# A change to a kernel

A Trainium2 kernel in Tile. Each change is traced through the code before it is run; then its result is given, and at the end why.

## The inputs

From the reference program:

~~~python
D_MODEL = 1024
BATCH = 1
SEQ = 512
DEPTH = 1
N_MEM = 256
RMS_EPS = 1e-6
GN_EPS = 1e-5
ATT_HEADS = 8
ATT_HEAD_DIM = 64
ATT_WIDTH = ATT_HEADS * ATT_HEAD_DIM
ROT_DIM = ATT_HEAD_DIM // 4
ROPE_THETA = 500000.0
DILATED_PATTERNS = ((128, 1), (512, 4), (2048, 16))
RET_HEADS = 4
RET_HEAD_DIM = 128
RET_WIDTH = RET_HEADS * RET_HEAD_DIM
RET_CHUNK = 128
RET_ROPE_THETA = 10000.0
MIX_WIDTH = ATT_WIDTH + RET_WIDTH
IN_PROJ_WIDTH = 3 * ATT_WIDTH + 4 * RET_WIDTH
XATT_HEADS = 4
XATT_HEAD_DIM = D_MODEL // XATT_HEADS
FFN_HIDDEN = -(-(8 * D_MODEL) // (3 * 256)) * 256
GRID_W = 64
CTX_LEN = 256
EPS = 1e-6
N_MOD = 6
GDN_HEADS = 8
GDN_DK = 128
GDN_DV = 128
GDN_CONV = 5
GDN_CHUNK = 64
DT_MIN = 0.001
DT_MAX = 0.1
GDN_QKV_W = GDN_HEADS * (2 * GDN_DK + GDN_DV)
MLA_HEADS = 8
MLA_Q_LORA = 384
MLA_KV_LORA = 256
MLA_NOPE = 128
MLA_ROPE = 64
MLA_V = 128
MLA_QK = MLA_NOPE + MLA_ROPE
Q_BLOCK = 128
ROPE_THETA_2 = 10000.0
ROPE_AXIS = MLA_ROPE // 2
D_FF = 4 * D_MODEL
def setup_inputs(seed=0):
    out = dict(first_inputs(seed))
    for name, value in second_inputs(seed + 1).items():
        if name != "x":
            out[name + "_2"] = value
    return out
def setup_inputs(seed=0):
    import zlib
    import numpy as np
    out = dict(_drawn_inputs(seed))
    spreads = {}
    factors = {'ret_gn_g': 2.725,
     'ctx_2': 5.697,
     'b_mod_2': 7.742,
     'norm_attn_2': 8.0,
     'norm_mlp_2': 8.0,
     'gdn_out_norm_2': 8.0,
     'mla_q_a_norm_2': 8.0,
     'mla_kv_a_norm_2': 8.0,
     'w_uq_2': 2.993,
     'q_norm_2': 8.0,
     'k_norm_2': 8.0}
    for name, (base, spread) in spreads.items():
        noise = np.random.default_rng([zlib.crc32(name.encode()), seed]).standard_normal(out[name].shape)
        drawn = base * np.exp(spread * noise) if base else spread * noise
        out[name] = jnp.asarray(drawn.astype(out[name].dtype))
    for name, factor in factors.items():
        out[name] = (out[name] * factor).astype(out[name].dtype)
    return out
~~~

## The kernel

This version passes the check below. Parts that the changes do not touch are left out, as marked.

~~~python
import math
from contextlib import ExitStack
import numpy as np
import concourse.bass as bass
import concourse.tile as tile
from concourse import mybir
F32 = mybir.dt.float32
F32R = mybir.dt.float32r
BF = mybir.dt.bfloat16
AF = mybir.ActivationFunctionType
OP = mybir.AluOpType
AX = mybir.AxisListType
PSUM = bass.MemoryType.PSUM
P = 128
D = 1024
T = 512
NEG = -1.0e30
PHASE_A = dict(a=((4, 18), (2, 16)))
PHASE_B = dict(a=((3, 15), (2, 8)), w=((3, 4), (2, 7), (1.5, 4), (1, 3)))
PHASE_C = dict(a=((6, 6), (4, 4), (3, 3), (2, 3)), t=((3, 3), (2, 8)))
PHASE_D = dict(a=((4, 21), (2, 20)))
BANKS_A = dict(pt=2, sc=3, fl=1)
BANKS_B = dict(pt=2, sc=4)
BANKS_C = dict(pt=1, sc=3, pa=2)
def constants():
# ... lines 26 to 28 left out
    def tab(rot, theta):
        inv = np.float32(theta) ** (-(np.arange(0, rot, 2, dtype=np.float32) / np.float32(rot)))
        ang = (pos[:, None] * inv[None, :].astype(np.float32)).astype(np.float64)
        return np.cos(ang).astype(np.float32), np.sin(ang).astype(np.float32)
    def tok(a):
        return np.ascontiguousarray(a.reshape(4, 128, -1).transpose(1, 0, 2))
    for nm, rot, theta in (("ropa", 16, 500000.0), ("ropr", 128, 10000.0)):
        co, si = tab(rot, theta)
        c[nm] = tok(np.concatenate([co, co, -si, si], axis=1))
    p = np.arange(128)[:, None]
    m = np.arange(512)[None, :]
# ... lines 40 to 52 left out
    for ps in (t // 64, t % 64):
# ... lines 54 to 63 left out
class Kernel:
    def __init__(self, ctx, tc, ap):
        self.ctx, self.tc, self.nc, self.ap = ctx, tc, tc.nc, ap
        e = ctx.enter_context
        self.const = e(tc.tile_pool(name="const", bufs=1))
        self.wp = e(tc.tile_pool(name="wp", bufs=2))
        self.xt = e(tc.tile_pool(name="xt", bufs=1))
        self.tmp = e(tc.tile_pool(name="tmp", bufs=2))
        self.fill_stack = ExitStack()
        self.fill = self.fill_stack.enter_context(tc.tile_pool(name="fill", bufs=1, side="right"))
        self.xs_stack = ExitStack()
        self.xs = self.xs_stack.enter_context(tc.tile_pool(name="xs", bufs=1))
        self.dram = e(tc.tile_pool(name="dram", bufs=1, space=bass.MemoryType.DRAM))
        self.pg = e(tc.tile_pool(name="pgp", bufs=2, space=PSUM))
        self.psum(**BANKS_A)
        self.wlo_eng = self.nc.vector
        self.steps = None
        self.ident = self.load_const("ident", [128, 128])
        self.mhalf = self.const.tile([128, 8], F32, name="mhalf")
        self.nc.gpsimd.memset(self.mhalf, -0.5)
    def psum(self, **banks):
        if getattr(self, "ps", None) is not None:
            self.ps_stack.close()
        self.ps_stack = ExitStack()
        self.ps = self.ps_stack.enter_context(self.tc.tile_pool(name="ps", bufs=1, space=PSUM, reuse_waits="tile"))
        self.banks = banks
    def bank(self, shape, tag):
        if tag == "pg":
            return self.pg.tile(shape, F32, name=tag)
        return self.ps.tile(shape, F32, name=tag, bufs=self.banks[tag])
    def phase(self, **sizes):
        if getattr(self, "pages", None) is not None:
            self.phase_stack.close()
        self.phase_stack = ExitStack()
        self.pages = None
        if sizes:
            self.pages = self.phase_stack.enter_context(self.tc.tile_pool(name="pages", bufs=1, reuse_waits="tile"))
        self.sizes = {k: sorted(v) for k, v in sizes.items()}
    def page(self, shape, dtype=F32, s="a"):
        n = 4 * math.prod(shape)
        for kib, bufs in self.sizes[s]:
            if n <= kib * 1024:
                tag = f"{s}{int(kib * 1024)}"
                return self.pages.tile([128] + list(shape), dtype, name=tag, tag=tag, bufs=bufs)
        raise ValueError(n)
    def load_const(self, name, shape, page=False):
        t = self.page(shape[1:]) if page else self.const.tile(shape, F32, name=name)
        self.nc.sync.dma_start(t, self.ap[name])
        return t
    def brow(self, src, n=D):
        t = self.page([n])
        a = bass.AP(tensor=src.tensor, offset=src.offset, ap=[[0, 128], [1, n]])
        self.nc.sync.dma_start(t, a)
        return t
    def split(self, hi, lo, src, scale=None):
        nc = self.nc
        if scale is None:
            nc.scalar.activation(hi, src, AF.Copy)
            nc.vector.tensor_tensor(lo, src, hi.bitcast(F32), op=OP.subtract)
        else:
            nc.scalar.activation(hi, src, AF.Copy, scale=scale)
            nc.vector.scalar_tensor_tensor(lo, src, scale, hi.bitcast(F32), op0=OP.mult, op1=OP.subtract)
    def weights(self, w, k0, kt, f0, fn, again=0):
        nc = self.nc
        c0 = fn - again
        out, kg = [], 1024 // fn
        for g in range(0, kt, kg):
            n = min(kg, kt - g)
            r0 = (k0 + g) * 128
            raw = self.wp.tile([128, n, fn], F32, name="wraw", bufs=2)
            src = w[r0:r0 + n * 128].rearrange("(k p) f -> p k f", p=128)
            nc.sync.dma_start(raw[:, :, :c0], src[:, :, f0:f0 + c0])
            if again:
                nc.sync.dma_start(raw[:, :, c0:], src[:, :, f0 + c0 - again:f0 + c0])
            if self.steps is not None:
                next(self.steps, None)
            hi = self.wp.tile([128, n, fn], F32R, name="whi", bufs=2)
            lo = self.wp.tile([128, n, fn], F32R, name="wlo", bufs=2)
            nc.scalar.activation(hi, raw, AF.Copy)
            self.wlo_eng.tensor_tensor(lo, raw, hi.bitcast(F32), op=OP.subtract)
            out += [(hi[:, i], lo[:, i]) for i in range(n)]
        return out
    def mm3(self, out, a, b, start, stop):
        mm = self.nc.tensor.matmul
        mm(out, a[0], b[0], start=start, stop=False)
        mm(out, a[0], b[1], start=False, stop=False)
        mm(out, a[1], b[0], start=False, stop=stop)
    def rstd(self, ss, n, eps, tag="rstd", out=None):
        g = self.nc.gpsimd
        w = ss.shape[1]
        t = self.tmp.tile([128, w], F32, name=tag + "m")
        g.tensor_scalar(t, ss, 1.0 / n, eps, op0=OP.mult, op1=OP.add)
        r = self.tmp.tile([128, w], F32, name=tag) if out is None else out
        g.tensor_tensor(r, t, self.mhalf[:, :w], op=OP.pow)
        return r
    def sumsq(self, src, tag="ss"):
        junk = self.tmp.tile([128, D], BF, name="junk", bufs=1)[:, :src.shape[-1]]
        ss = self.tmp.tile([128, 1], F32, name=tag)
        self.nc.scalar.activation(junk, src, AF.Square, accum_out=ss)
        return ss
    def xT_tiles(self, nk=8, n=T):
        hi = self.xt.tile([128, nk, n], F32R, name="xhi")
        lo = self.xt.tile([128, nk, n], F32R, name="xlo")
        return hi, lo
    def pre(self, i, norm=True):
        A = self.pre_g[:, 8 * i:8 * i + 8]
        XT = self.xT_tiles()
        if norm:
            self.mod_T(self.x, A, None, lambda k: [v[:, k] for v in XT])
        else:
            self.turned(self.x, 0, A, None, lambda k: [v[:, k] for v in XT], ("pt", "sc"))
            self.turned(self.x, 2, A, None, lambda k: [v[:, k] for v in XT], ("pt", "sc"))
            ss = self.const.tile([128, 4], F32, name="ssx", tag=f"ssx{i}")
            for t in range(4):
                junk = self.tmp.tile([128, D], BF, name="junk", bufs=1)
                self.nc.scalar.activation(junk, self.x[t], AF.Square, accum_out=ss[:, t:t + 1])
            self.rx = self.const.tile([128, 4], F32, name="rx", tag=f"rx{i}")
            self.rstd(ss, D, 1e-6, out=self.rx)
        return self.by_k(XT)
    def turned(self, xs, t0, A, B, out, tags):
        nc = self.nc
        for k in range(8):
# ... lines 186 to 194 left out
            if k % 2:
                nc.scalar.activation(f, p2, AF.Identity, scale=A[:, k:k + 1], bias=B[:, k:k + 1])
            else:
                nc.vector.tensor_scalar(f, p2, A[:, k:k + 1], B[:, k:k + 1], op0=OP.mult, op1=OP.add)
            self.split(*to, f)
    def mod_T(self, xs, A, B, out, tags=("pt", "sc")):
        nc = self.nc
        xn = {}
        for t0 in range(0, len(xs), 2):
            for t in (t0, t0 + 1):
                r = self.rstd(self.sumsq(xs[t]), D, 1e-6)
                xn[t] = self.page([D])
                nc.vector.tensor_scalar(xn[t], xs[t], r, None, op0=OP.mult)
            self.turned(xn, t0, A, B, out, tags)
    def proj_tok(self, X, w, f0, nt=4, fn=256, W=None):
        kt = len(X)
        W = W or self.weights(w, 0, kt, f0, fn)
        for t2 in range(nt // 2):
            ps = self.bank([128, 2, fn], "pg")
            for i in range(2):
                t = 2 * t2 + i
                for k in range(kt):
                    a = [v[:, t * 128:t * 128 + 128] for v in X[k]]
                    self.mm3(ps[:, i], a, W[k], k == 0, k == kt - 1)
            yield t2, ps
    def proj_feat(self, X, w, f0, nf=2, n=T, parts=1):
        kt = len(X)
        W = self.weights(w, 0, kt, f0, nf * 128)
        ps = {}
        m = n // parts
        for i in range(parts):
            for f in range(nf):
                if i == 0:
                    ps[f] = self.bank([128, n], "pg")
                for k in range(kt):
                    a = [v[:, f * 128:f * 128 + 128] for v in W[k]]
                    self.mm3(ps[f][:, i * m:i * m + m], a, [v[:, i * m:i * m + m] for v in X[k]], k == 0, k == kt - 1)
                if i == parts - 1:
                    yield f, ps[f]
    def out_proj(self, YT, w, k0, sink):
        kt = len(YT)
        for c in range(4):
            ps = [self.bank([128, 256], ("sc", "pg")[t % 2]) for t in range(4)]
            W = []
            for g in range(0, kt, 4):
                W += self.weights(w, k0 + g, min(4, kt - g), c * 256, 256)
                if c == 3 and g + 4 < kt <= g + 8:
                    continue
                for t in range(4):
                    for i in range(len(W)):
                        k = kt - len(W) + i if g + 4 >= kt else g + i
                        self.mm3(ps[t], [v[:, t * 128:t * 128 + 128] for v in YT[k]], W[i], k == 0, k == kt - 1)
                W = []
            for t in range(4):
                sink(c, t, ps[t])
    def post(self, g, add=None):
        nc = self.nc
        gB = self.brow(g)
        y = add or [self.page([D]) for t in range(4)]
        ss = [self.tmp.tile([128, 4], F32, name=f"yss{t}", bufs=1) for t in range(4)]
        def take(c, t, p):
            cs = slice(c * 256, c * 256 + 256)
            junk = self.tmp.tile([128, 256], BF, name="yjunk", bufs=1)
            if add is None:
                nc.scalar.activation(junk, p, AF.Square, accum_out=ss[t][:, c:c + 1])
                nc.vector.tensor_tensor(y[t][:, cs], p, gB[:, cs], op=OP.mult)
            else:
                a = add[t][:, cs]
                nc.vector.tensor_tensor(a, p, a, op=OP.add)
                nc.scalar.activation(junk, a, AF.Square, accum_out=ss[t][:, c:c + 1])
                nc.gpsimd.tensor_tensor(a, a, gB[:, cs], op=OP.mult)
        def end():
            for t in range(4):
                s1 = self.tmp.tile([128, 1], F32, name="yss")
                nc.vector.tensor_reduce(s1, ss[t], AX.X, OP.add)
                r = self.rstd(s1, D, 1e-6)
                nc.vector.scalar_tensor_tensor(self.x[t], y[t], r, self.x[t], op0=OP.mult, op1=OP.add)
        return take, end
    @staticmethod
    def by_k(XT):
        return [[v[:, k] for v in XT] for k in range(8)]
    def rope(self, v, tab, hn, half):
        nc = self.nc
        n = 2 * half
        for t0 in (0, 2):
            a, b = self.page([2, hn, n]), self.page([2, hn, n])
            vt = v[:, t0:t0 + 2]
            def tb(i, j):
                return tab[:, t0:t0 + 2, None, i:j].to_broadcast([128, 2, hn, j - i])
            nc.vector.tensor_tensor(a, vt[..., :n], tb(0, n), op=OP.mult)
            nc.vector.tensor_tensor(b[..., :half], vt[..., half:n], tb(n, n + half), op=OP.mult)
            nc.vector.tensor_tensor(b[..., half:], vt[..., :half], tb(n + half, 2 * n), op=OP.mult)
            nc.vector.tensor_tensor(vt[..., :n], a, b, op=OP.add)
    def to_feat(self, v, c0):
        pt = self.bank([128, 4, 128], "pt")
        for t in range(4):
            self.nc.tensor.transpose(pt[:, t], v[:, t, c0:c0 + 128], self.ident)
        r = self.page([512], F32R), self.page([512], F32R)
        self.split(r[0], r[1], pt.rearrange("p a b -> p (a b)"))
        return r
    def mixer(self):
        nc, ap = self.nc, self.ap
        w = ap["w_in"][0]
        W0 = self.weights(w, 0, 8, 0, 256)
        for t in (2, 3):
            nc.sync.dma_start(self.x[t], ap["x"][0, t * 128:t * 128 + 128])
        XT = self.pre(0, False)
        rx = self.rx
        y = [self.page([D]) for t in range(4)]
        def proj(f0, func=AF.Copy, W=None):
            o = self.page([4, 256])
            for t2, ps in self.proj_tok(XT, w, f0, W=W):
                for i in range(2):
                    t = 2 * t2 + i
                    nc.scalar.activation(o[:, t], ps[:, i], func, scale=rx[:, t:t + 1])
            return o
        def dilated(q, k, v, h0):
            for h in range(4):
# ... lines 313 to 317 left out
                den = self.tmp.tile([128, 4], F32, name="aden")
                for i in range(4):
# ... lines 320 to 322 left out
                    a = max(n, 256)
                    self.mm3(sc[:, :a], [v_[rows, i * 128:i * 128 + 128] for v_ in qT], [v_[rows, :a] for v_ in kT], True, True)
                    pr = self.page([512])
                    mx = self.tmp.tile([128, 1], F32, name="amx")
                    nc.vector.tensor_tensor_reduce(pr[:, :n], sc[:, :n], cmask[:, c0:], 1.0, NEG, OP.add, OP.max, accum_out=mx)
                    nm = self.tmp.tile([128, 1], F32, name="anm")
                    nc.vector.tensor_scalar(nm, mx, -0.125, None, op0=OP.mult)
                    nc.scalar.activation(pr[:, :n], pr[:, :n], AF.Exp, bias=nm, scale=0.125)
                    nc.vector.tensor_tensor_reduce(pr[:, :n], pr[:, :n], cnt[:, c0:], 1.0, 0.0, OP.mult, OP.add, accum_out=den[:, i:i + 1])
                    pt = self.bank([128, 4, 128], "pt")
# ... lines 333 to 338 left out
                rd = self.tmp.tile([128, 4], F32, name="ard")
                nc.vector.reciprocal(rd, den)
                sq = self.page([4, 64])
                ss = self.tmp.tile([128, 4], F32, name="ass")
# ... lines 343 to 348 left out
                for t in range(4):
                    nc.gpsimd.tensor_scalar(y[t][:, g * 64:g * 64 + 64], ya[:, t], r[:, t:t + 1], None, op0=OP.mult)
        def retention(q, k, v, c, dec2, rg):
            for hh in range(2):
# ... lines 353 to 368 left out
                mv = self.tmp.tile([128, 4, 2], F32, name="rmv")
                for t in range(4):
                    bs = self.tmp.tile([128, 6], F32, name="rbs")
                    nc.vector.bn_stats(bs, po[:, t])
                    nc.vector.bn_aggr(mv[:, t], bs)
                va = self.tmp.tile([128, 4], F32, name="rva")
                nc.gpsimd.tensor_scalar(va, mv[:, :, 1], 1e-5, None, op0=OP.add)
                r = self.tmp.tile([128, 4], F32, name="rr")
# ... lines 377 to 381 left out
        for c in range(2):
            q, k, v = (proj(f0 + c * 256, W=W0 if f0 + c == 0 else None) for f0 in (0, 512, 1024))
            if c == 0:
# ... lines 385 to 388 left out
                MT = self.memory_T()
# ... lines 390 to 407 left out
        YT = self.xT_tiles()
# ... lines 409 to 416 left out
    def memory_T(self):
        nc, ap = self.nc, self.ap
        gB = self.brow(ap["mem_norm_g"])
        MT = [self.xs.tile([128, 4, 256], F32R, name=f"x{t}") for t in range(4)]
# ... lines 421 to 431 left out
    def memory(self, M):
        ap = self.ap
        w = ap["w_kv_mem"][0]
        K, V = [], []
        for h in range(4):
            W = self.weights(w, 0, 8, h * 256, 256)
# ... lines 438 to 444 left out
        for h in range(4):
            W = self.weights(w, 0, 8, D + h * 256, 256)
            vp = self.page([2, 2, 256], F32R)
            for t in range(2):
                ps = self.bank([128, 256], "pg")
                for k in range(8):
                    self.mm3(ps, [v[:, t * 128:t * 128 + 128] for v in M[k]], W[k], k == 0, k == 7)
                self.split(vp[:, 0, t], vp[:, 1, t], ps)
            V.append(vp)
        return K, V
    def cross(self):
        nc, ap = self.nc, self.ap
        K, V = self.memkv
        XT = self.pre(1, False)
        rs, nrs = (self.const.tile([128, 4], F32, name=nm) for nm in ("rxs", "nrxs"))
        nc.gpsimd.tensor_scalar(rs, self.rx, 1.0 / 16, None, op0=OP.mult)
        nc.gpsimd.tensor_scalar(nrs, self.rx, -1.0 / 16, None, op0=OP.mult)
        OT = []
        def queries(h):
            q = [self.page([2, 512], F32R) for _ in range(2)]
            for f, ps in self.proj_feat(XT, ap["w_q_mem"][0], h * 256, parts=1 + (h == 0)):
                self.split(q[0][:, f], q[1][:, f], ps)
            return q
        def attend(h, q):
            pT = [self.page([2, 512], F32R) for _ in range(2)]
            pts = [self.bank([128, 4, 128], "pt") for _ in range(2)]
            for t2 in range(2):
                sc = self.bank([128, 2, 256], "sc")
                for i in range(2):
                    t = 2 * t2 + i
                    for d in range(2):
                        self.mm3(sc[:, i], [v[:, d, t * 128:t * 128 + 128] for v in q], [K[h][:, j, d] for j in range(2)], d == 0, d == 1)
                mx = self.tmp.tile([128, 2], F32, name="xmx")
                nc.vector.tensor_reduce(mx, sc, AX.X, OP.max)
                nm = self.tmp.tile([128, 2], F32, name="xnm")
                nc.vector.tensor_tensor(nm, mx, nrs[:, 2 * t2:2 * t2 + 2], op=OP.mult)
                p = self.page([2, 256])
                l = self.tmp.tile([128, 2], F32, name="xl")
                for i in range(2):
                    nc.scalar.activation(p[:, i], sc[:, i], AF.Exp, bias=nm[:, i:i + 1], scale=rs[:, 2 * t2 + i:2 * t2 + i + 1], accum_out=l[:, i:i + 1])
                rl = self.tmp.tile([128, 2], F32, name="xrl")
                nc.vector.reciprocal(rl, l)
# ... lines 487 to 492 left out
            for d in range(2):
                op = self.page([2, 512], F32R)
                o = [op[:, 0], op[:, 1]]
                ps = self.bank([128, 512], "pg")
                for m in range(2):
                    self.mm3(ps, [V[h][:, j, m, d * 128:d * 128 + 128] for j in range(2)], [v[:, m] for v in pT], m == 0, m == 1)
                self.split(o[0], o[1], ps)
                OT.append(o)
# ... lines 501 to 508 left out
    def swiglu(self):
        nc, ap = self.nc, self.ap
        XT = self.pre(2)
        w, wd = ap["w_gate_up"][0], ap["w_down"][0]
        y = [self.page([D]) for _ in range(4)]
        def hidden(f0, nf):
            out, sg = [], []
            for f, ps in self.proj_feat(XT, w, f0 * 128, nf, parts=1 + (f0 == 0)):
                g = self.page([512])
                nc.scalar.activation(g, ps, AF.Silu)
                sg.append(g)
            for f, ps in self.proj_feat(XT, w, 2816 + f0 * 128, nf):
                nc.vector.tensor_tensor(sg[f], sg[f], ps, op=OP.mult)
                h = self.page([2, 512], F32R)
                self.split(h[:, 0], h[:, 1], sg[f])
                out.append([h[:, 0], h[:, 1]])
            return out
        def keep(c, t, p):
            nc.scalar.activation(y[t][:, c * 256:c * 256 + 256], p, AF.Copy)
        H = []
        for f in range(0, 12, 2):
            H += hidden(f, 2)
        self.prepare()
        self.out_proj(H, wd, 0, keep)
        H = []
        for f in range(12, 22, 2):
            H += hidden(f, 2)
        take, end = self.post(ap["post_ffn_g"], y)
        self.out_proj(H, wd, 12, take)
        end()
    def dbg(self, name, t):
        if name in self.ap:
            self.nc.sync.dma_start(self.ap[name], t)
    def rows_T(self, srcs, tag, func=None, eng=None, pool=None):
        nc = self.nc
        n = sum(k for _, k in srcs)
        r = (pool or self.tmp).tile([128, 128], F32, name="rows" + (tag if pool else "r"), bufs=1)[:n]
# ... lines 546 to 551 left out
        pt = self.bank([128, n], "pt")
        nc.tensor.transpose(pt, r, self.ident[:n, :n])
        return pt
    def cols(self, srcs, tag, pool=None, eng=None):
        pt = self.rows_T(srcs, tag, None, eng, pool)
        c = (pool or self.const).tile([128, pt.shape[1]], F32, name=tag)
        self.nc.vector.tensor_copy(c, pt)
        return c
    def modulation_inputs(self):
        nc, ap = self.nc, self.ap
        pt = self.rows_T([(ap["c_2"], 8), (ap["c_ctx_2"], 8)], "crow", AF.Silu, nc.scalar, self.fill)
        cs = self.fill.tile([128, 8, 32], F32, name="cs")
        nc.gpsimd.memset(cs, 0.0)
        nc.vector.tensor_copy(cs[:, :, :2], pt.rearrange("p (v k) -> p k v", v=2))
        bm = self.cols([(ap["b_mod_2"], 48)], "bmod", self.fill, nc.scalar)
        self.mod_in = cs, bm
    def modulation(self):
        nc, ap = self.nc, self.ap
        cs, bm = self.mod_in
        mods = self.mods = self.const.tile([128, 48, 2], F32, name="mods")
        w = ap["w_mod_2"][0]
        self.modrow = {}
        bank = {}
        def products(j, k, raw):
# ... lines 576 to 578 left out
            for q in range(4):
                nc.tensor.matmul(ps[32 * q:32 * q + 32], cs[:, k], raw[:, 256 * q:256 * q + 256], start=k == 0, stop=k == 7, tile_position=(0, 32 * q))
            if k < 7:
                return
            m = self.fill.tile([128, 256], F32, name="fm")
# ... lines 584 to 591 left out
            if j in (2, 5):
                pr = self.bank([8, 128], "fl")
                nc.tensor.transpose(pr, mods[:, 8 * j:8 * j + 8, 0], self.ident)
                r = self.fill.tile([8, 128], F32, name="fr")
                nc.vector.tensor_copy(r, pr)
                d = self.modrow[j] = self.dram.tile([8, 128], F32, name=f"modrow{j}")
                nc.scalar.dma_start(d, r)
        todo = []
        for j in range(6):
            for k in range(8):
                raw = self.fill.tile([128, 1024], F32, name="fraw", bufs=3)
                nc.sync.dma_start(raw, w[k * 128:k * 128 + 128, j * 1024:j * 1024 + 1024])
                todo.append((j, k, raw))
                if len(todo) > 2:
                    products(*todo.pop(0))
                yield
        for t in todo:
            products(*t)
    def gain_shift(self, g, sh, sc, v, tag):
        a = self.const.tile([128, 8], F32, name=tag)
        self.nc.vector.scalar_tensor_tensor(a, self.mods[:, sc * 8:sc * 8 + 8, v], 1.0, g, op0=OP.add, op1=OP.mult)
        return a, self.mods[:, sh * 8:sh * 8 + 8, v]
    def prepare(self):
# ... lines 615 to 618 left out
        self.hc = self.hc_stack.enter_context(self.tc.tile_pool(name="hc", bufs=1, side="right", reuse_waits="tile"))
        def cols(srcs, tag):
            return self.cols([(ap[nm], n) for nm, n in srcs], tag, None, nc.scalar)
        norms = cols([("norm_attn_2", 8), ("norm_mlp_2", 8)], "norms")
        self.gsx = self.gain_shift(norms[:, :8], 0, 1, 0, "gsx")
        self.gsm = self.gain_shift(norms[:, 8:], 3, 4, 0, "gsm")
        gsc = self.gain_shift(norms[:, :8], 0, 1, 1, "gsc")
        HC = [self.hc.tile([128, 4, 256], F32R, name="hc", tag=f"hc{i}") for i in range(4)]
        ctx = []
        for t in range(2):
            c = self.page([D])
            nc.scalar.dma_start(c, ap["ctx_2"][0, t * 128:t * 128 + 128])
            ctx.append(c)
        self.mod_T(ctx, *gsc, lambda k: [HC[2 * (k // 4) + i][:, k % 4] for i in range(2)])
        self.HC = [[HC[2 * (k // 4) + i][:, k % 4] for i in range(2)] for k in range(8)]
        self.convw = cols([("conv_qkv_2", 120)], "convw")
        self.onw = cols([("gdn_out_norm_2", 1)], "onw")
        self.qan = cols([("mla_q_a_norm_2", 3)], "qan")
        self.kvan = cols([("mla_kv_a_norm_2", 2)], "kvan")
        self.gains = [cols([(nm, 1)], nm[:2]) for nm in ("q_norm_2", "k_norm_2")]
        con = self.const
        self.sel = con.tile([64, 16], F32R, name="sel16")
        s0 = self.tmp.tile([64, 16], F32, name="sel0", bufs=1)
        nc.scalar.dma_start(s0, ap["sel16"])
        nc.scalar.activation(self.sel, s0, AF.Copy)
        self.ones = con.tile([128, 1], F32, name="ones")
        nc.gpsimd.memset(self.ones, 1.0)
        self.idb = con.tile([128, 128], BF, name="idb")
        nc.vector.tensor_copy(self.idb, self.ident)
        tri = self.page([3, 128])
        nc.scalar.dma_start(tri, ap["tri"])
        self.msk = con.tile([128, 2, 128], BF, name="gmask")
        nc.vector.tensor_scalar(self.msk, tri[:, :2], -1.0, -NEG, op0=OP.add, op1=OP.mult)
    def second(self):
        nc, ap = self.nc, self.ap
        HC = self.HC
        XT = self.xT_tiles()
        xd = self.dram.tile([T, D], F32, name="xd")
        self.store_x(xd)
        self.mod_T(self.x, *self.gsx, lambda k: [XT[i][:, k] for i in range(2)])
        H = self.by_k(XT)
        self.phase()
        self.xs_stack.close()
        self.hb_stack = ExitStack()
        self.hb = self.hb_stack.enter_context(self.tc.tile_pool(name="hb", bufs=1, side="right", reuse_waits="tile"))
        self.wlo_eng = nc.gpsimd
        self.phase(**PHASE_B)
        w = ap["w_in_2"][0]
        GD = self.dram.tile([8, 128, 512], F32, name="gd")
        def gates(j, take):
            for f in range(4):
                for i, ps in self.proj_feat(H, w, 4832 + 1024 * j + f * 256):
                    p = self.page([512])
                    nc.scalar.activation(p, ps, AF.Sigmoid)
                    take(2 * f + i, p)
        def tail():
            self.latent = self.mla_latent(H, HC, w)
            gates(0, lambda i, p: nc.scalar.dma_start(GD[i], p))
        OD = self.gdn(H, HC, w, tail)
        self.wlo_eng = nc.vector
        self.psum(**BANKS_C)
        self.phase(**PHASE_C)
        MD = self.mla(*self.latent)
        SM = {}
# ... lines 683 to 688 left out
        def branch(src, wb, gate):
            X = []
# ... lines 691 to 703 left out
        def gate0(i):
            p = self.page([512])
            nc.sync.dma_start(p, GD[i])
            return p
        A = branch(OD, "w_branch_gdn_2", gate0)
        B = branch(MD, "w_branch_mla_2", SM.__getitem__)
        Y = []
        for p, q in zip(A, B):
            nc.gpsimd.tensor_tensor(p, p, q, op=OP.add)
            y = self.page([2, 512], F32R)
            self.split(y[:, 0], y[:, 1], p)
            Y.append([y[:, 0], y[:, 1]])
        self.load_x(xd)
        def residual(m):
            mB = self.brow(self.modrow[m])
            def sink(c, t, ps):
                cs = slice(c * 256, c * 256 + 256)
                u = self.page([256])
                nc.vector.tensor_tensor(u, ps, mB[:, cs], op=OP.mult)
                nc.gpsimd.tensor_tensor(self.x[t][:, cs], self.x[t][:, cs], u, op=OP.add)
            return sink
        self.out_proj(Y, ap["w_out_2"][0], 0, residual(2))
        XT = self.xT_tiles()
        self.mod_T(self.x, *self.gsm, lambda k: [XT[i][:, k] for i in range(2)])
        H = self.by_k(XT)
        sink = residual(5)
        k0 = 0
        for n in (12, 12, 8):
            R = []
            for f in range(k0, k0 + n, 2):
                for _, ps in self.proj_feat(H, ap["w_mlp_in_2"][0], f * 128, parts=1 + (f == 0)):
                    p = self.page([512])
# ... lines 736 to 739 left out
                    R.append([y[:, 0], y[:, 1]])
            self.out_proj(R, ap["w_mlp_out_2"][0], k0, sink)
            k0 += n
    def rope2(self, v, tab, n):
        nc = self.nc
        a, b = self.page([n, 64]), self.page([n, 64])
        v4, b4 = (x.rearrange("p t (s h i) -> p t s h i", s=2, h=2) for x in (v, b))
        si = tab[:, :, 64:].rearrange("p t (s h i) -> p t s h i", s=2, h=2)
        nc.vector.tensor_tensor(a, v, tab[:, :, :64], op=OP.mult)
        for h in range(2):
            nc.vector.tensor_tensor(b4[:, :, :, h], v4[:, :, :, 1 - h], si[:, :, :, h], op=OP.mult)
        nc.vector.tensor_tensor(v, a, b, op=OP.add)
    def mla_latent(self, H, HC, w):
# ... lines 753 to 756 left out
        rot = con.tile([128, 64], F32, name="rotg")
        nm = ap["k_norm_2"]
        nc.sync.dma_start(rot, bass.AP(tensor=nm.tensor, offset=nm.offset + 128, ap=[[0, 128], [1, 64]]))
        ropx = con.tile([128, 4, 128], F32, name="ropx")
        nc.sync.dma_start(ropx, ap["ropx"])
        Z = [self.page([704]) for _ in range(6)]
        for f0, fn in ((0, 256), (256, 256), (512, 192)):
            W = self.weights(w, 0, 8, 4128 + f0, fn)
# ... lines 765 to 768 left out
        kr = con.tile([128, 6, 64], F32, name="kr")
        ssr = con.tile([128, 6], F32, name="ssr")
        CQ = [con.tile([128, 2, 512], F32R, name="cq", tag=f"inv{k}") for k in range(3)]
        CKV = [[self.hc.tile([128, 768], F32R, name="ckv", tag=f"hc{2 * k + i}") for i in range(2)] for k in range(2)]
        for t in range(6):
# ... lines 774 to 779 left out
            junk = self.tmp.tile([128, D], BF, name="junk", bufs=1)
# ... lines 781 to 795 left out
        ropq = con.tile([128, 512], F32, name="ropq", tag="ropx")
        nc.scalar.dma_start(ropq, ap["ropq"])
        gq = con.tile([128, 1], F32, name="gq")
        nm = ap["q_norm_2"]
# ... lines 800 to 803 left out
    def mla(self, CQ, CKV, kr, ssr, ropq):
        nc, ap = self.nc, self.ap
        act, dve, mm = nc.scalar.activation, nc.vector, nc.tensor.matmul
        gq, gk = self.gains
        MD = self.dram.tile([8, 128, 512], F32, name="md")
# ... lines 809 to 813 left out
        KR = self.page([2, 768], F32R)
# ... lines 815 to 820 left out
        def roots(parts, n, extra, eps, tag):
            pq = self.bank([128, n], "pt")
            for t in range(n):
                for i, v in enumerate(parts):
                    d = v.shape[0]
                    mm(pq[:, t:t + 1], v[:, t * 128:t * 128 + 128], self.ones[:d], start=i == 0, stop=i == len(parts) - 1)
            ss = self.tmp.tile([128, n], F32, name=tag + "s")
            if extra is None:
                dve.tensor_copy(ss, pq)
            else:
                dve.tensor_tensor(ss, pq, extra, op=OP.add)
            return self.rstd(ss, *eps, tag)
        VP, WP = {}, {}
        def inputs(h):
            if h % 2 == 0:
                WP[0] = self.weights(ap["w_ukv_2"][0], 0, 2, h * 256, 512)
            W = self.weights(ap["w_uq_2"][0], 0, 3, h * 192, 256, 64)
# ... lines 838 to 840 left out
            QN = self.page([2, 512], F32R)
# ... lines 842 to 851 left out
            QR = self.page([2, 512], F32R)
            self.split(QR[:, 0], QR[:, 1], f)
            rq = roots([sqn, sqr[:64]], 4, None, (1, 192e-6), "mq")
            nrq = self.tmp.tile([128, 4], F32, name="mnq")
            nc.gpsimd.tensor_scalar(nrq, rq, -1.0, None, op0=OP.mult)
            KT = self.page([2, 768], F32R)
# ... lines 858 to 886 left out
        def attend(h, QN, QR, rq, nrq, KT, rkB):
            V = VP.pop(h)
            o = self.page([512], s="t")
            for t2 in range(2):
                p2 = []
                for i in range(2):
                    t = 2 * t2 + i
                    ts = slice(t * 128, t * 128 + 128)
                    m2 = self.tmp.tile([128, 2], F32, name="mm2", bufs=4)
# ... lines 896 to 902 left out
                    nm = self.tmp.tile([128, 1], F32, name="mnm", bufs=4)
                    dve.scalar_tensor_tensor(nm, m2[:, 0:1], m2[:, 1:2], nrq[:, t:t + 1], op0=OP.max, op1=OP.mult)
                    l = self.tmp.tile([128, 1], F32, name="ml2", bufs=4)
                    act(p, p, AF.Exp, bias=nm, scale=rq[:, t:t + 1], accum_out=l)
                    rl = self.tmp.tile([128, 1], F32, name="mrl", bufs=4)
# ... lines 908 to 910 left out
                PT = []
# ... lines 912 to 924 left out
        for h in range(8):
            nxt = inputs(h + 1) if h < 7 else None
            attend(h, *inp)
            inp = nxt
        return MD
    def gdn_gates(self, H, HC, w):
        nc, ap = self.nc, self.ap
        W = self.weights(w, 0, 8, 4096, 32)
        lg = self.page([768])
        for X, n, o in ((HC, 256, 0), (H, 512, 256)):
            ps = self.bank([32, n], "pg")
            for k in range(8):
                self.mm3(ps, W[k], X[k], k == 0, k == 7)
            nc.scalar.activation(lg[:32, o:o + n], ps, AF.Copy)
        pt = self.bank([128, 6, 32], "pt")
        for t in range(6):
            nc.tensor.transpose(pt[:, t], lg[:32, t * 128:t * 128 + 128], self.ident[:32, :32])
        par = self.tmp.tile([128, 2, 16], F32, name="gpar", bufs=1)
        for i, nm in enumerate(("gdn_dt_bias_2", "gdn_a_log_2")):
            nc.sync.dma_start(par[:, i], bass.AP(tensor=ap[nm].tensor, offset=ap[nm].offset, ap=[[0, 128], [1, 16]]))
        C = [128, 6, 16]
        def bc(a):
            return a[:, None, :].to_broadcast(C)
        def new(n):
            return self.const.tile(C, F32, name=n)
# ... lines 950 to 956 left out
        nc.scalar.activation(yy, yy, AF.Ln, bias=1.0)
        nc.vector.scalar_tensor_tensor(lb, xx[:, :, :16], 0.0, lb, op0=OP.min, op1=OP.subtract)
        nc.vector.scalar_tensor_tensor(x, x, 0.0, yy[:, :, 16:], op0=OP.max, op1=OP.add)
        nc.scalar.activation(par[:, 1], par[:, 1], AF.Exp)
        nc.vector.scalar_tensor_tensor(x, x, -1.0, bc(par[:, 1]), op0=OP.mult, op1=OP.mult)
        tri = self.load_const("tri", [128, 3, 128], True)
        pc = self.bank([128, 4, 6, 8], "pg")
        nc.tensor.matmul(pc[:, 0], tri[:, 0], x[:, :, :8], start=True, stop=True)
        nc.tensor.matmul(pc[:, 1], tri[:, 1], x[:, :, 8:], start=True, stop=True)
        for d in range(2):
            nc.tensor.matmul(pc[:, 2 + d], tri[:, 2], x[:, :, 8 * d:8 * d + 8], start=True, stop=True)
        gp = self.page([6, 64])
        nc.gpsimd.memset(gp, 0.0)
        for d in range(2):
            sl = slice(8 * d, 8 * d + 8)
# ... lines 972 to 980 left out
        rg = self.const.tile([64, 768], F32R, name="rg")
# ... lines 982 to 991 left out
    def gdn(self, H, HC, w, tail):
        nc, ap = self.nc, self.ap
        mm, act, dve = nc.tensor.matmul, nc.scalar.activation, nc.vector
        con = self.const
        sel, cw, onw, ones, idb, msk = self.sel, self.convw, self.onw, self.ones, self.idb, self.msk
        X, L, Y = (self.hb.tile([128, 32, 32], F32, name="inv", tag=f"inv{k}") for k in range(3))
        tm = [con.tile([128, 136], F32, name=f"invt{v}") for v in range(2)]
        nc.gpsimd.memset(X, 0.0)
        def conv(ps, tile):
            raw, acc = (self.page([sum(p.shape[1] for p in ps)]) for _ in range(2))
            o = 0
            for p in reversed(ps):
                n = p.shape[1]
                act(raw[:, o:o + n], p, AF.Copy)
                act(acc[:, o:o + n], p, AF.Copy, scale=cw[:, 48 + tile:49 + tile])
                for i in (0, 1, 3, 4):
                    wi = cw[:, 24 * i + tile:24 * i + tile + 1]
                    a, b = max(0, 2 - i), min(n, n + 2 - i)
                    y = acc[:, o + a:o + b]
                    v = raw[:, o + a + i - 2:o + b + i - 2]
                    dve.scalar_tensor_tensor(y, v, wi, y, op0=OP.mult, op1=OP.add)
                o += n
            act(acc, acc, AF.Silu)
            return acc, raw
        def product(W, X, f, n, tag):
            ps = self.bank([128, n], tag)
            for k in range(8):
                self.mm3(ps, [v[:, f * 128:f * 128 + 128] for v in W[k]], X[k], k == 0, k == 7)
            return ps
        def ahead(f0):
            W = self.weights(w, 0, 8, f0, 256)
            return W, [product(W, HC, f, 256, "sc") for f in range(2)]
        def feat(f0, both, first=None):
            W, pc = first or (None, None)
            W = W or self.weights(w, 0, 8, f0, 256)
            for f in range(2):
                r = [product(W, H, f, 512, "pg")]
                if both:
                    r.append(pc[f] if pc else product(W, HC, f, 256, "pg"))
                yield r
        def turn(src, dst, n=6):
            for a, m in ((0, min(n, 4)), (4, n - 4)):
                if m > 0:
                    pt = self.bank([128, m, 128], "pt")
                    for t in range(m):
                        nc.tensor.transpose(pt[:, t], src[:, (a + t) * 128:(a + t) * 128 + 128], self.ident)
                    act(dst[:, a:a + m], pt, AF.Copy)
        OD = self.dram.tile([8, 128, 512], F32, name="od")
        def inputs(pair):
            h0 = 2 * pair
            qT, sq_, kT, ktok, vtok = [], [], [], [], []
            fk = fv = None
            if pair == 0:
                fv = None, ahead(2048)[1]
                fk = ahead(1024)
            kc = [conv(ps, 8 + h0 + f) for f, ps in enumerate(feat(1024 + pair * 256, True, fk))]
            r = []
            for c, raw in kc:
                kt = self.page([6, 128])
                turn(c, kt)
                ss = self.tmp.tile([128, 6], F32, name="kss")
                for t in range(6):
                    act(raw[:, t * 128:t * 128 + 128], kt[:, t], AF.Square, accum_out=ss[:, t:t + 1])
                r.append(self.rstd(ss, 1, 1e-6, "krs"))
                ktok.append(kt)
            qc = [conv(ps, h0 + f) for f, ps in enumerate(feat(pair * 256, False))]
            for f in range(2):
                kt = ktok[f]
                dve.tensor_tensor(kt, kt, r[f][:, :, None].to_broadcast([128, 6, 128]), op=OP.mult)
                kT.append(self.page([6, 128]))
                turn(kt.rearrange("p a b -> p (a b)"), kT[f])
            vc = [conv(ps, 16 + h0 + f) for f, ps in enumerate(feat(2048 + pair * 256, True, fv))]
            for q, sq in qc:
                qT.append(q)
                act(sq, q, AF.Square)
                pq = self.bank([128, 4], "pt")
                for t in range(4):
                    mm(pq[:, t:t + 1], sq[:, t * 128:t * 128 + 128], ones, start=True, stop=True)
                s1 = self.tmp.tile([128, 4], F32, name="qss")
                dve.tensor_copy(s1, pq)
# ... lines 1072 to 1077 left out
        def states(pair, qT, sq_, kT, ktok, vtok):
# ... lines 1079 to 1081 left out
            def blk(b):
                return slice(32 * b, 32 * b + 32)
            E, M = {}, {}
            for h in range(2):
                pg = [self.bank([128, n, 128], "sc") for n in (2, 4)]
                pk = self.bank([128, 4, 128], "sc")
                for c in range(6):
                    k = kT[h][:, c]
                    mm(pg[c >= 2][:, c - 2 * (c >= 2)], k, k, start=True, stop=True)
                    if c >= 2:
                        mm(pk[:, c - 2], k, qT[h][:, (c - 2) * 128:(c - 1) * 128], start=True, stop=True)
                for d in range(2):
                    i = d * 8 + h0 + h
                    ec, e = self.page([2, 128], s="w"), self.page([4, 128], s="w")
                    for a, n in ((0, 2), (2, 4)):
                        pe = self.bank([128, n, 128], "sc" if a else "pt")
                        pf = pe.rearrange("p a b -> p (a b)")
                        mm(pf, sel[:, i:i + 1].to_broadcast([64, 128]), g["rows"][:, a * 128:(a + n) * 128], start=True, stop=False)
                        mm(pe, idb, msk[:, d, None, :].to_broadcast([128, n, 128]), start=False, stop=True)
                        for c in range(n):
                            act((e if a else ec)[:, c], pe[:, c], AF.Exp, bias=g["nb"][:, a + c, i:i + 1])
                    m = self.page([6, 128], s="w")
                    dve.tensor_tensor(m[:, :2], ec, pg[0], op=OP.mult)
                    dve.tensor_tensor(m[:, 2:], e, pg[1], op=OP.mult)
                    dve.tensor_tensor(e, e, pk, op=OP.mult)
                    for b in range(4):
                        xb, mb = X[blk(b), lane[h, d]], m[blk(b), :, blk(b)]
                        if d == 0:
                            act(xb, mb, AF.Copy)
                        else:
                            dve.transpose(xb, mb)
                    E[h, d], M[h, d] = e, m
            dve.transpose(L, X.rearrange("p n i -> p i n"))
            nc.gpsimd.memset(Y, 0.0)
            nc.gpsimd.memset(Y.rearrange("p a b -> p (a b)")[:, ::33], 1.0)
            for j in range(31):
                n = 31 - j
                vs = [(v, (j + 2 - v) // 2, slice(v, j + 1, 2)) for v in range(min(2, j + 1))]
                for v, w, b in vs:
                    t_ = tm[v][:, :n * w].rearrange("p (a b) -> p a b", a=n)
# ... lines 1122 to 1180 left out
            S = self.page([4, 128], s="w")
            O = [self.page([4, 128], s="w") for h in range(2)]
            for s in range(6):
# ... lines 1184 to 1196 left out
                for h in range(2):
                    for d, c, i, St in st[h]:
                        r[h, d] = vtok[h][:, c]
                        if s:
                            r[h, d] = self.hb.tile([128, 128], F32, name="gr", bufs=4)
                            dve.scalar_tensor_tensor(r[h, d], kv[h][:, d, 0], g["negc"][:, c, i:i + 1], vtok[h][:, c], op0=OP.mult, op1=OP.add)
                        if s >= 2:
                            u[h, d] = self.hb.tile([128, 128], F32, name="gou", bufs=4)
# ... lines 1205 to 1208 left out
                for h in range(2):
                    for d, c, i, St in st[h]:
                        if s < 5:
                            vd[h, d] = self.hb.tile([128, 128], F32, name="gvd", bufs=4)
                            dve.tensor_scalar(vd[h, d], kv[h][:, d, 0], g["bd"][:, c, i:i + 1], None, op0=OP.mult)
                        if s >= 2:
                            vn[h, d] = self.hb.tile([128, 128], F32, name="gvn", bufs=4)
# ... lines 1216 to 1239 left out
        def output(pair, O, sq_):
# ... lines 1241 to 1246 left out
            for h in range(2):
                o = O[h]
                t4 = [self.tmp.tile([128, 4], F32, name=f"on{j}") for j in range(3)]
                for t in range(4):
                    junk = self.tmp.tile([128, D], BF, name="junk", bufs=1)[:, :128]
# ... lines 1252 to 1266 left out
        for pair in range(4):
            O = states(pair, *inp)
# ... lines 1269 to 1275 left out
    def load_x(self, src, pages=True, eng=None):
        self.x = [self.page([D]) if pages else self.xs.tile([128, D], F32, name=f"x{t}") for t in range(4)]
        for t in range(4):
            (eng or self.nc.sync).dma_start(self.x[t], src[t * 128:t * 128 + 128])
    def store_x(self, dst):
        for t in range(4):
            self.nc.scalar.dma_start(dst[t * 128:t * 128 + 128], self.x[t])
def build(ctx, tc, ap, stages=("mixer",)):
    ctx.enter_context(tc.manual_schedule(engines={mybir.EngineType.SP}))
    K = Kernel(ctx, tc, ap)
    K.phase(**PHASE_A)
    K.pre_g = K.cols([(ap[nm], 8) for nm in ("pre_mix_g", "pre_mem_g", "pre_ffn_g")], "preg")
    K.x = [K.xs.tile([128, D], F32, name=f"x{t}") for t in range(4)]
# ... lines 1289 to 1299 left out
_INS = [
# ... lines 1301 to 1306 left out
_STAGES = ("mixer", "cross", "swiglu", "second")
def kernel(**inputs):
# ... lines 1309 to 1316 left out
    for name, a in arrays.items():
        ap[name.split("_", 1)[1]] = nc.dram_tensor(name, a.shape, mybir.dt.from_np(a.dtype), kind="ExternalInput").ap()
    ap["out"] = nc.dram_tensor("out_0_dram", (1, T, D), F32, kind="ExternalOutput").ap()
# ... lines 1320 to 1324 left out
~~~

## The check

Each version is built for the chip and then run in the instruction-level simulator with its race detector on. The run must end, and the outputs must be finite and agree with the reference within bounds. A version can fail by a data race, a semaphore race, a deadlock, NaN or inf, wrong values, a read of memory that it has not written, or a refusal by the build. The simulator fills memory that was never written with NaN and refuses most reads of bytes that still belong to an earlier tile. Tile gives a tile its slot at its first write; tiles of one tag take their slots in the order in which the code first writes them, while other ready work may be reordered; a deadlock over slots is found when the kernel is built.

## Change 1, to the kernel above

~~~diff
--- before.py
+++ after.py
@@ -123,7 +123,7 @@
         else:
             nc.scalar.activation(hi, src, AF.Copy, scale=scale)
             nc.vector.scalar_tensor_tensor(lo, src, scale, hi.bitcast(F32), op0=OP.mult, op1=OP.subtract)
-    def weights(self, w, k0, kt, f0, fn, again=0):
+    def weights(self, w, k0, kt, f0, fn, again=0, kept=False):
         nc = self.nc
         c0 = fn - again
         out, kg = [], 1024 // fn
@@ -137,8 +137,10 @@
                 nc.sync.dma_start(raw[:, :, c0:], src[:, :, f0 + c0 - again:f0 + c0])
             if self.steps is not None:
                 next(self.steps, None)
-            hi = self.wp.tile([128, n, fn], F32R, name="whi", bufs=2)
-            lo = self.wp.tile([128, n, fn], F32R, name="wlo", bufs=2)
+            if kept:
+                hi, lo = (self.page([n, fn], F32R) for _ in range(2))
+            else:
+                hi, lo = (self.wp.tile([128, n, fn], F32R, name=nm, bufs=2) for nm in ("whi", "wlo"))
             nc.scalar.activation(hi, raw, AF.Copy)
             self.wlo_eng.tensor_tensor(lo, raw, hi.bitcast(F32), op=OP.subtract)
             out += [(hi[:, i], lo[:, i]) for i in range(n)]
@@ -231,6 +233,11 @@
                     self.mm3(ps[f][:, i * m:i * m + m], a, [v[:, i * m:i * m + m] for v in X[k]], k == 0, k == kt - 1)
                 if i == parts - 1:
                     yield f, ps[f]
+    def product(self, W, X, f, n, tag):
+        ps = self.bank([128, n], tag)
+        for k in range(8):
+            self.mm3(ps, [v[:, f * 128:f * 128 + 128] for v in W[k]], X[k], k == 0, k == 7)
+        return ps
     def out_proj(self, YT, w, k0, sink):
         kt = len(YT)
         for c in range(4):
@@ -262,7 +269,7 @@
                 a = add[t][:, cs]
                 nc.vector.tensor_tensor(a, p, a, op=OP.add)
                 nc.scalar.activation(junk, a, AF.Square, accum_out=ss[t][:, c:c + 1])
-                nc.gpsimd.tensor_tensor(a, a, gB[:, cs], op=OP.mult)
+                (nc.vector if c == 3 else nc.gpsimd).tensor_tensor(a, a, gB[:, cs], op=OP.mult)
         def end():
             for t in range(4):
                 s1 = self.tmp.tile([128, 1], F32, name="yss")
@@ -533,6 +540,7 @@
         H = []
         for f in range(12, 22, 2):
             H += hidden(f, 2)
+        self.early = self.weights(ap["w_in_2"][0], 0, 8, 2048, 256, kept=True)
         take, end = self.post(ap["post_ffn_g"], y)
         self.out_proj(H, wd, 12, take)
         end()
@@ -654,14 +662,14 @@
         HC = self.HC
         XT = self.xT_tiles()
         xd = self.dram.tile([T, D], F32, name="xd")
-        self.store_x(xd)
         self.mod_T(self.x, *self.gsx, lambda k: [XT[i][:, k] for i in range(2)])
         H = self.by_k(XT)
+        self.store_x(xd)
+        self.early = [self.product(self.early, HC, f, 256, "sc") for f in range(2)]
         self.phase()
         self.xs_stack.close()
         self.hb_stack = ExitStack()
         self.hb = self.hb_stack.enter_context(self.tc.tile_pool(name="hb", bufs=1, side="right", reuse_waits="tile"))
-        self.wlo_eng = nc.gpsimd
         self.phase(**PHASE_B)
         w = ap["w_in_2"][0]
         GD = self.dram.tile([8, 128, 512], F32, name="gd")
@@ -1013,11 +1021,7 @@
                 o += n
             act(acc, acc, AF.Silu)
             return acc, raw
-        def product(W, X, f, n, tag):
-            ps = self.bank([128, n], tag)
-            for k in range(8):
-                self.mm3(ps, [v[:, f * 128:f * 128 + 128] for v in W[k]], X[k], k == 0, k == 7)
-            return ps
+        product = self.product
         def ahead(f0):
             W = self.weights(w, 0, 8, f0, 256)
             return W, [product(W, HC, f, 256, "sc") for f in range(2)]
@@ -1042,8 +1046,9 @@
             qT, sq_, kT, ktok, vtok = [], [], [], [], []
             fk = fv = None
             if pair == 0:
-                fv = None, ahead(2048)[1]
+                fv = None, self.early
                 fk = ahead(1024)
+                self.wlo_eng = nc.gpsimd
             kc = [conv(ps, 8 + h0 + f) for f, ps in enumerate(feat(1024 + pair * 256, True, fk))]
             r = []
             for c, raw in kc:
~~~

### Trace

**Step 1. The hunks, in order.**
1. `weights` gains `kept=False`.
2. With `kept`, `hi` and `lo` come from `self.page([n, fn], F32R)` instead of the `wp` tags `whi`/`wlo`; otherwise the two `wp` tiles are made as before.
3. `product` becomes a method: one bank of the given tag, eight `mm3` calls.
4. In `post.take`, the gain multiplication of column block `c == 3` moves from GpSimd to the vector engine.
5. `swiglu` calls `self.weights(..., 2048, 256, kept=True)` after the second batch of `hidden`, before `post`.
6. `second`: `store_x(xd)` moves after `mod_T`; two `sc` products with `HC` are made before `self.phase()`; the `wlo_eng` assignment is removed.
7. `gdn`: the local `product` becomes an alias of the method.
8. `gdn.inputs`: `fv` takes `self.early`; the `ahead(2048)` call goes; `wlo_eng = nc.gpsimd` is set after `ahead(1024)`.

**Step 2. Which pages the kept weights take.** With `fn=256`, `kg = 1024 // 256 = 4`. For `kt=8` the loop runs at g=0 and g=4, each with n=4. Each trip asks for two pages of `[4, 256]`: `n = 4 * 1024 = 4096` bytes. `PHASE_A = dict(a=((4, 18), (2, 16)))` is sorted to (2,16), (4,18); 4096 does not fit 2048, so the tag is `a4096` with 18 slots. Four slots of `a4096` are taken: hi and lo for g=0, hi and lo for g=4. Their last readers are the matmuls of `self.product(self.early, HC, f, 256, "sc")` in `second`. So they stay held through the rest of `swiglu`.

**Step 3. What else holds `a4096` at that point?** The phase is still A on the printed lines: `second` is the first printed place that replaces it, with `self.phase()` and then PHASE_B. Part of `build` and `prepare` is left out.
- `y = [self.page([D]) for _ in range(4)]`: 4 × 1024 × 4 = 4096 bytes each, so 4 slots. They are first written by `keep` in the first `out_proj`, and read last in `end()`.
- `h = self.page([2, 512], F32R)`: 4096 bytes. The first batch of 12 is read last by the first `out_proj`. The second batch, `range(12, 22, 2)`, makes five calls with two each: 10 slots, read last by the second `out_proj`.
- `g = self.page([512])` is 2048 bytes and belongs to the other tag.
- `self.x` is in `xs`, the transposed input in `xt`, `HC` in `hc`; none of them uses the tag.

First half: 4 + 12 = 16 of 18, which fits. Second half before `early`: 4 + 10 = 14. After `early`: 14 + 4 = 18. The tag is full.

**Step 4. Who asks next?** `take, end = self.post(ap["post_ffn_g"], y)` starts with `gB = self.brow(g)`. `brow` does `t = self.page([n])` with n=1024: 4096 bytes, tag `a4096` again. It is the nineteenth live tile. Without the hunk it was the fifteenth. Since tiles of one tag are first written in code order, `gB` comes after the four kept tiles and cannot overtake them. Its write is `self.nc.sync.dma_start(t, a)`, so that DMA must wait until one of the 18 is released.

**Step 5. Can one of the 18 be released while that DMA waits?** Each group in turn.
- The y pages: `end()` reads `y[t]` after `take` has multiplied by `gB[:, cs]`. That needs `gB` itself. No release.
- The kept pages: read by `product` in `second`, into `sc` banks. These `sc` tiles are first written after the `sc` tiles of the second `out_proj` (`("sc", "pg")[t % 2]`) and of `mod_T`, which reads `self.x` after `end()`. So they too stand behind `gB`.
- The ten `h` pages: the second `out_proj` reads every `YT[k]` in each of c=0..3. kt=10, so the groups are g=0, 4, 8. For c=0 every group is multiplied at once. At c=3, g=4, the test `8 < 10 <= 12` holds, so those weights wait for g=8. The earliest release is `YT[0..3]`, after c=3, g=0, t=3. That needs the weights of c=0, 1, 2 and of c=3's first group.

Those weights arrive by `nc.sync.dma_start(raw[:, :, :c0], ...)` in `weights`, with `self.wp` holding two `wraw` slots. So the question is whether they can be issued before the `gB` DMA.

**Step 6. The order on the SP queue.** `build` opens with `ctx.enter_context(tc.manual_schedule(engines={mybir.EngineType.SP}))`: SP is excepted from the automatic reordering and runs as written. `gB` is loaded inside `post`, called before `self.out_proj(H, wd, 12, take)`. So every `wd` load of that projection stands behind the `gB` DMA. The Trainium skill says on DMA that a semaphore wait happens on the issuing sequencer before dispatch, so a waiting `gB` load holds SP there. The first `wraw` of c=0 is never loaded, no matmul of the projection runs, no `h` page is freed, and the `gB` load waits on the `h` pages. The circle is closed.

**Step 7. Could the two-slot `wraw` let some work through first?** The early weights use two `wraw` tiles, converted into pages 15 to 18; their loads precede `gB`. No `wd` load of the second projection precedes it. A look for an accidental free slot: the first batch of `h` is already free, and was counted so; `prepare`'s `ctx` and normalised pages are read by its `mod_T`, and were not counted either. The minimum of live tiles is already 19. The printed lines leave no slack.

**Step 8. The remaining places.** The vector multiplication for c=3 reads and writes SBUF fp32, legal for that engine; `end()` reads the same bytes afterwards through tracked tiles. `store_x` now reads `self.x` after `mod_T`, which does not write it, and before `xs_stack.close()`. `self.early` is rebound from weights to banks only after the comprehension has read the list. `feat` with `first=(None, banks)` loads `W` itself, as before. `wlo_eng` stays vector for one more `weights` call; both engines reach the SBUF operands. The two held `sc` banks plus two from `ahead(1024)` make 4, the count in BANKS_B; where that bank set is opened is left out.

**Step 9. Forecast.** One fault stands out: 19 simultaneously live tiles of a tag with 18 slots, whose nineteenth write is an SP load ahead of the loads that would free a slot. It does not depend on timing, because tag order and SP order are both fixed. Tile finds slot deadlocks when it builds, so the kernel is expected to stop there, before any numbers exist. What would weaken this is an SP schedule freer than `manual_schedule` indicates.

Verdict before the run: it deadlocks (chance of passing: 6 in 100).

### Result

The version deadlocked.

~~~text
DeadlockException: Deadlock detected!
Tile a4096_8430 (needed by I-8431, InstDMACopy from kernel.py::116) is waiting for a slot of tag 'a4096' (without tag= or offset=, a tile's tag is its name) of pool 'pages' (bufs=18); all of that tag's slots are held by a4096_6039, a4096_6040, a4096_6041, a4096_6042, a4096_7842, a4096_7871, a4096_7978, a4096_8007, a4096_8114, a4096_8143, a4096_8250, a4096_8279, a4096_8386, a4096_8415, a4096_8420, a4096_8421, a4096_8426, a4096_8427.
If the tiles on a line above must be live at the same time, raise bufs= for their tag or give some of them another tag.
  line 1325, in kernel: with tile.TileContext(nc) as tc, ExitStack() as ctx:
~~~

## Trying a fix

Step 4 found it: a4096_8430 is the `gB` page. The list holds four y pages (6039 to 6042), ten h pages (7842 to 8415) and four kept pages (8420 to 8427). The kept pages must be requested after the projection's loads, which free the h pages.

~~~diff
--- before.py
+++ after.py
@@ -541,7 +541,7 @@
         for f in range(12, 22, 2):
             H += hidden(f, 2)
-        self.early = self.weights(ap["w_in_2"][0], 0, 8, 2048, 256, kept=True)
         take, end = self.post(ap["post_ffn_g"], y)
         self.out_proj(H, wd, 12, take)
+        self.early = self.weights(ap["w_in_2"][0], 0, 8, 2048, 256, kept=True)
         end()
     def dbg(self, name, t):
~~~

During the projection 4 y, 10 h and 1 `gB` page make 15 of 18. Three kept pages fit at once, and the fourth waits for an h page whose last read needs no later load. Before `end()` the two `wraw` tiles drain through the same conversions. In `second`, 4 kept and 4 normalised pages fit. The remaining risk is the two `sc` banks held across left-out lines until `gdn.inputs`; nothing printed exceeds four there. Chance of passing: 88 in 100.

The patched version passed the check.

The patched version passed the simulator check; it was not run on a chip. The patch cures the fault and keeps the early product. It gives up requesting the kept weights ahead of the projection. "must be requested after the projection's loads" is too strong: a nineteenth slot or another tag would also meet the message, space permitting. Those loads also free no pages themselves; the matmuls they feed do.

## Why change 1 failed

The rule comes from the message and the code: tiles live at once may not outnumber `bufs`, unless a holder can end without anything that must wait for the blocked write, whether by queue order, by its data or by the order of a tag. Here the sync queue is left in written order by `manual_schedule(engines={mybir.EngineType.SP})`, and every holder's last read stood behind the `gB` load. Before the change the `gB` page was the fifteenth of 18, so its load never waited for a page of the coming projection.

On a chip. The build stops while the instructions are being ordered, so no program exists and nothing reaches a chip.

The trace in hindsight. The forecast was right, and steps 3 to 6 decided it. Step 6 rests on a reading of `manual_schedule`, whose effect on SP no printed line spells out; the deadlock agrees with it. Step 8's "one more `weights` call" depends on where `gdn_gates` is called, which is left out. Its count of four `sc` banks depends on where `BANKS_B` is opened, also left out; the patched version keeps the early banks and passes, so they cause no failure there. The message bears out step 7's search for an accidental free slot: all 18 were held.

To carry over. When a change holds tiles of a shared tag across a later stage, count every tile of that tag live at the next first write, and check whether any holder can be released without an instruction that waits for that write, by queue order, by its data or by the order of a tag.
